# FFN up-projection window pairs: joined hi/lo matmuls through a combined t_lo/t_hi view, two-step evacuation of P1 and C11, and the remaining weight sums moved from GpSimd to VectorE

A Trainium2 kernel in raw Bass, reviewed for correctness before it was run.

## The reference

~~~python
import jax, jax.numpy as jnp
from jax import lax
import numpy as np
D_MODEL = 1024
BATCH = 1
SEQ = 512
DEPTH = 1
N_HEADS = 8
N_KV = 2
GQ = N_HEADS // N_KV
HD = 64
Q_WIDTH = N_HEADS * HD
KV_WIDTH = N_KV * HD
WINDOW = 128
BLK = 128
N_FGROUPS = 4
FG_DIM = 128
F_WIDTH = N_FGROUPS * FG_DIM
N_BUCKETS = 32
MAX_DIST = 128
D_FF = 2816
EPS = 1e-6
NEG = -1e30
IN_WIDTH = Q_WIDTH + 2 * KV_WIDTH + F_WIDTH + 2 * D_MODEL
kernel_name = "hybrid_window_gqa_fnet_gated_macaron"
def _rms(x, g):
    xf = x.astype(jnp.float32)
    y = xf * lax.rsqrt(jnp.mean(xf * xf, axis=-1, keepdims=True) + EPS)
    return (y * g.astype(jnp.float32)).astype(x.dtype)
def _swiglu(h, w_up, w_down):
    gate, up = jnp.split(h @ w_up, 2, axis=-1)
    return (jax.nn.silu(gate) * up) @ w_down
def _t5_bucket_and_rel():
    rel = (np.arange(3 * BLK)[None, :] - BLK) - np.arange(BLK)[:, None]
    half = N_BUCKETS // 2
    max_exact = half // 2
    ret = (rel > 0).astype(np.int32) * half
    n = np.abs(rel)
    n_safe = np.maximum(n, 1).astype(np.float32)
    large = max_exact + (np.log(n_safe / max_exact) / np.log(MAX_DIST / max_exact)
                         * (half - max_exact)).astype(np.int32)
    large = np.minimum(large, half - 1)
    bucket = ret + np.where(n < max_exact, n, large)
    return rel, bucket.astype(np.int32)
def _window_attention(q, k, v, sink, rel_bias):
    B, S = q.shape[0], q.shape[1]
    nb = S // BLK
    qb = q.reshape(B, nb, BLK, N_KV, GQ, HD).astype(jnp.float32)
    pad = ((0, 0), (BLK, BLK), (0, 0))
    kp = jnp.pad(k, pad).reshape(B, nb + 2, BLK, N_KV, HD)
    vp = jnp.pad(v, pad).reshape(B, nb + 2, BLK, N_KV, HD)
    def win(t):
        return jnp.concatenate([t[:, :-2], t[:, 1:-1], t[:, 2:]], axis=2).astype(jnp.float32)
    kw, vw = win(kp), win(vp)
    s = jnp.einsum('bnqkgd,bnjkd->bnkgqj', qb, kw) * (HD ** -0.5)
    rel, bucket = _t5_bucket_and_rel()
    bias = rel_bias.astype(jnp.float32)[bucket]
    bias = jnp.transpose(bias, (2, 0, 1)).reshape(N_KV, GQ, BLK, 3 * BLK)
    key_idx = np.arange(nb)[:, None] * BLK - BLK + np.arange(3 * BLK)[None, :]
    mask = (np.abs(rel) <= WINDOW)[None] & ((key_idx >= 0) & (key_idx < S))[:, None, :]
    mask = jnp.asarray(mask)[None, :, None, None]
    s = jnp.where(mask, s + bias, NEG)
    sk = sink.astype(jnp.float32).reshape(1, 1, N_KV, GQ, 1, 1)
    m = jnp.maximum(s.max(axis=-1, keepdims=True), sk)
    p = jnp.exp(s - m)
    w = p / (p.sum(axis=-1, keepdims=True) + jnp.exp(sk - m))
    o = jnp.einsum('bnkgqj,bnjkd->bnqkgd', w, vw)
    return o.reshape(B, S, Q_WIDTH).astype(q.dtype)
def _fourier_mix(f):
    B, S = f.shape[0], f.shape[1]
    fg = f.astype(jnp.float32).reshape(B, S, N_FGROUPS, FG_DIM)
    y = jnp.fft.fft2(fg, axes=(1, 3), norm="ortho").real
    return y.reshape(B, S, F_WIDTH).astype(f.dtype)
def setup_inputs(seed: int = 0) -> dict:
    key = jax.random.key(seed)
    ks = jax.random.split(key, 20)
    f32 = jnp.float32
    def w(k, shape, fan_in):
        return jax.random.normal(k, shape, f32) * (fan_in ** -0.5)
    def gain(k, shape):
        return 1.0 + 0.02 * jax.random.normal(k, shape, f32)
    return {
        "x": jax.random.normal(ks[0], (BATCH, SEQ, D_MODEL), f32),
        "g_ffn1": gain(ks[1], (DEPTH, D_MODEL)),
        "w_up1": w(ks[2], (DEPTH, D_MODEL, 2 * D_FF), D_MODEL),
        "w_down1": w(ks[3], (DEPTH, D_FF, D_MODEL), D_FF),
        "g_mix": gain(ks[4], (DEPTH, D_MODEL)),
        "w_in": w(ks[5], (DEPTH, D_MODEL, IN_WIDTH), D_MODEL),
        "b_gate": 0.01 * jax.random.normal(ks[6], (DEPTH, 2 * D_MODEL), f32),
        "sink": 0.5 * jax.random.normal(ks[7], (DEPTH, N_HEADS), f32),
        "rel_bias": 0.5 * jax.random.normal(ks[8], (N_BUCKETS, N_HEADS), f32),
        "w_branch_a": w(ks[9], (DEPTH, Q_WIDTH, D_MODEL), Q_WIDTH),
        "w_branch_b": w(ks[10], (DEPTH, F_WIDTH, D_MODEL), F_WIDTH),
        "w_out": w(ks[11], (DEPTH, D_MODEL, D_MODEL), D_MODEL),
        "g_ffn2": gain(ks[12], (DEPTH, D_MODEL)),
        "w_up2": w(ks[13], (DEPTH, D_MODEL, 2 * D_FF), D_MODEL),
        "w_down2": w(ks[14], (DEPTH, D_FF, D_MODEL), D_FF),
        "g_final": gain(ks[15], (D_MODEL,)),
    }
def reference(x, g_ffn1, w_up1, w_down1, g_mix, w_in, b_gate, sink, rel_bias,
              w_branch_a, w_branch_b, w_out, g_ffn2, w_up2, w_down2, g_final):
    o_q = Q_WIDTH
    o_k = o_q + KV_WIDTH
    o_v = o_k + KV_WIDTH
    o_f = o_v + F_WIDTH
    for l in range(DEPTH):
        x = x + 0.5 * _swiglu(_rms(x, g_ffn1[l]), w_up1[l], w_down1[l])
        h = _rms(x, g_mix[l])
        z = h @ w_in[l]
        q, k, v = z[..., :o_q], z[..., o_q:o_k], z[..., o_k:o_v]
        f = z[..., o_v:o_f]
        gates = jax.nn.sigmoid(z[..., o_f:] + b_gate[l])
        gate_a, gate_b = gates[..., :D_MODEL], gates[..., D_MODEL:]
        y_a = _window_attention(q, k, v, sink[l], rel_bias) @ w_branch_a[l]
        y_b = _fourier_mix(f) @ w_branch_b[l]
        x = x + (gate_a * y_a + gate_b * y_b) @ w_out[l]
        x = x + 0.5 * _swiglu(_rms(x, g_ffn2[l]), w_up2[l], w_down2[l])
    return _rms(x, g_final)
_drawn_inputs = setup_inputs
def setup_inputs(seed=0):
    import zlib
    import numpy as np
    out = dict(_drawn_inputs(seed))
    spreads = {}
    factors = {'g_ffn1': 6.11,
     'g_mix': 7.208,
     'b_gate': 64.0,
     'sink': 8.0,
     'g_ffn2': 7.717,
     'g_final': 8.168}
    for name, (base, spread) in spreads.items():
        noise = np.random.default_rng([zlib.crc32(name.encode()), seed]).standard_normal(out[name].shape)
        drawn = base * np.exp(spread * noise) if base else spread * noise
        out[name] = __import__('jax').numpy.asarray(drawn.astype(out[name].dtype))
    for name, factor in factors.items():
        out[name] = (out[name] * factor).astype(out[name].dtype)
    return out
~~~

## The kernel before

This version passed the check below.

Parts that the change does not touch are left out, as marked.

~~~python
from contextlib import ExitStack
import numpy as np
import concourse.bass as bass
from concourse import mybir
F32 = mybir.dt.float32
F32R = mybir.dt.float32r
ACT = mybir.ActivationFunctionType
ALU = mybir.AluOpType
P = 128
SEQ, D_MODEL, D_FF = 512, 1024, 2816
N_HEADS, N_KV, HD = 8, 2, 64
GQ = N_HEADS // N_KV
BLK = WINDOW = 128
N_BUCKETS, MAX_DIST = 32, 128
N_FGROUPS, FG_DIM = 4, 128
Q_WIDTH, KV_WIDTH, F_WIDTH = N_HEADS * HD, N_KV * HD, N_FGROUPS * FG_DIM
EPS, NEG = 1e-6, -1e30
DK = D_MODEL // P
FK = D_FF // P
TB = SEQ // P
SLOTS = 4
BANKS = 4
DOWN_TILES = [list(range(14, 20)), list(range(2, 8)), list(range(8, 14)), [0, 1, 20, 21]]
DOWN_PARTS = [len(tiles) for tiles in DOWN_TILES]
assert sorted(sum(DOWN_TILES, [])) == list(range(FK)) and len(DOWN_PARTS) == SLOTS
DIRECT = 4
VECTOR_SUMS = 2
PAIRS = FK - DIRECT
assert DIRECT % 2 == 0 and PAIRS % 2 == 0
UP_GRANULES = 2 * DIRECT + SLOTS * PAIRS
G_UP = [0, None]
G_DOWN = [UP_GRANULES, None]
G_F = G_DOWN[0] + SLOTS * DK
G_K = G_F + N_FGROUPS
G_V, G_Q = G_K + 1, G_K + 2
G_B = G_Q + GQ
G_A = G_B + 2 * DK
G_OUT = G_A + 2 * DK
G_UP[1] = G_OUT + DK
G_DOWN[1] = G_UP[1] + UP_GRANULES
G_WIN = [g + 2 * DIRECT for g in G_UP]
G_END = G_DOWN[1] + SLOTS * DK
O_UP = [0, None]
O_DOWN = [2 * DIRECT, None]
O_F = O_DOWN[0] + DK
O_K = O_F
O_V, O_Q = O_K + 1, O_K + 2
O_B = O_Q + GQ
O_A = O_B + 2 * DK
O_OUT = O_A + 2 * DK
# ... lines 51 to 53 left out
B_SUM, B_RSTD = [4, 0, 4, 4], [5, 1, 5]
B_F, B_POS, B_COS, B_SIN, B_VT = [4, 5, 6, 7], [4, 5], 6, 7, 3
B_S = 4
B_PT, B_O = [2, 6], 3
B_B = [0, 1, 7]
HALF = SEQ // 2
T_B11, T_2, T_B21, T_4, T_1, T_3, T_B22, T_B12 = range(8)
T_HI_ORDER = [T_B11, T_1, T_B21, T_2, T_4, T_3, T_B22]
T_LO_ORDER = [T_B11, T_2, T_B21, T_4, T_1, T_3, T_B22]
HK = DK // 2
G0, G1, G2, G3 = range(4)
W_X, W_Y = [4, 5], [6, 7]
CONV = [7, 8, 9, 1, 2, 3, 4, 5, 6, 0, 10]
NHALF = SEQ // 2
TP = TB // 2
CH_AT = 2 * TP * NHALF
TABLE = CH_AT + 2 * FG_DIM
C_ALL, S_ODD, S_EVEN = slice(P, P + NHALF + 2), slice(0, P), slice(P + NHALF + 1, 2 * NHALF)
FILL = 8
X_SCALAR = [("h", 0), ("w", 0), ("h", 1), ("c", 0), ("h", 2), ("h", 3), ("h", 4), ("h", 5), ("h", 6), ("h", 7),
            ("w", 1), ("s", 0), ("s", 1), ("s", 2), ("s", 3), ("w", 2), ("w", 3), ("w", 4), ("d", 0), ("w", 5)]
X_VECTOR = [("h", 0), ("w", 0), ("x", 0), ("h", 1), ("h", 2), ("h", 3), ("h", 4), ("h", 5), ("h", 6), ("h", 7),
            ("x", 6), ("w", 1), ("x", 1), ("x", 2), ("x", 3), ("x", 4), ("x", 5), ("x", 7), ("v", 0), ("w", 2),
            ("w", 3), ("w", 4), ("d", 0), ("w", 5)]
NREL = 2 * WINDOW + 1
ROWS = 4 * DK + 2 * DK
# ... lines 80 to 106 left out
MIXER_TENSOR = """
# ... lines 108 to 125 left out
MIXER_SCALAR = """
# ... lines 127 to 135 left out
MIXER_VECTOR = """
# ... lines 137 to 161 left out
def landed(g):
    return 16 * (g // SLOTS + 1 - PAIRS * sum(g >= down for down in G_DOWN))
def window_count(q, group):
    if group == G3:
        return SLOTS * (q + 1) - (q == PAIRS - 1)
# ... lines 167 to 171 left out
def build(nc, io):
# ... lines 173 to 179 left out
    bias_rows = nc.dram_tensor("bias_rows", [N_HEADS, SEQ], F32, kind="Internal").ap()
    with ExitStack() as ctx:
        base = 16512
        at = [base]
        TILE_AT = SEQ * 4
# ... lines 185 to 199 left out
        mx, _, _ = place("mx", [P, 2, GQ], F32)
        negm, _, _ = place("negm", [P, 2, GQ], F32)
        sdiff, _, _ = place("sdiff", [P, 2, GQ], F32)
        psumr, _, _ = place("psumr", [P, 2, GQ], F32)
        esink, _, _ = place("esink", [P, 2, GQ], F32)
        den, _, _ = place("den", [P, 2, GQ], F32)
        rden, _, _ = place("rden", [P, 2, GQ], F32)
        at[0] = (at[0] + TILE_AT - 1) // TILE_AT * TILE_AT
        xT, _, _ = place("xT", [P, DK * SEQ], F32)
        h_hi, h_at, _ = place("h_hi", [P, DK * SEQ], F32R)
        h_lo, _, _ = place("h_lo", [P, DK * SEQ], F32R)
        t_sum, _, _ = place("t_sum", [P, 8, HK, HALF], F32, h_at)
        t_lo, _, _ = place("t_lo", [P, 7, HK, HALF], F32R, h_at)
        raw, _, _ = place("raw", [P, SLOTS, DK, P], F32)
        w_hi, _, _ = place("w_hi", [P, SLOTS, DK, P], F32R)
        w_lo, _, _ = place("w_lo", [P, SLOTS, DK, P], F32R)
        rstd, _, _ = place("rstd", [P, SEQ], F32)
        ssum, ssum_at, _ = place("ssum", [P, SEQ], F32)
        sq, _, _ = place("sq", [P, 2, SEQ], F32)
        p1_t, _, p1_size = place("p1_t", [P, 2, HALF], F32, ssum_at)
        u2_t, _, u2_size = place("u2_t", [P, 2, HALF], F32, ssum_at + p1_size)
        u3_t, _, _ = place("u3_t", [P, HALF], F32, ssum_at + p1_size + u2_size)
# ... lines 222 to 227 left out
        bias_row, br_at, _ = place("bias_row", [N_HEADS, SEQ], F32)
        assert br_at + SEQ * 4 == ua_at + 3 * SEQ * 4
        gate_t, up_t = [ga_t, gb_t], [ua_t, ub_t]
        s_a, _, _ = place("s_a", [P, GQ, 3 * BLK], F32, ssum_at)
        s_b, _, _ = place("s_b", [P, GQ, 3 * BLK], F32, ua_at)
        s_t = [s_a, s_b]
        uv_t, _, _ = place("uv_t", [P, 3, SEQ], F32, ssum_at)
        y_t, _, _ = place("y_t", [P, SEQ], F32)
        rows = y_t
        ident, _, _ = place("ident", [P, P], F32)
        ones_r, _, _ = place("ones_r", [P, P], F32R)
        assert at[0] % (TILE_AT // 2) == 0
        a_hi, act_at, a_size = place("a_hi", [P, FK * SEQ], F32R)
        a_lo, al_at, _ = place("a_lo", [P, FK * SEQ], F32R)
        a_t, _, _ = place("a_t", [P, FK * SEQ], F32, al_at)
        hf_at = al_at + (FK - 2 * DK) * SEQ * 4
        assert FK - 2 * DK >= DIRECT
        hf_hi, _, _ = place("hf_hi", [P, DK * SEQ], F32R, hf_at)
        hf_lo, _, _ = place("hf_lo", [P, DK * SEQ], F32R, hf_at + DK * SEQ * 4)
        t_hi, _, t_size = place("t_hi", [P, 7, HK, HALF], F32R, act_at)
        raw_b, _, raw_size = place("raw_b", [P, SLOTS, DK, P], F32, act_at + t_size)
        assert t_size + raw_size <= a_size
        pair_raw = [raw_b, raw]
        assert at[0] <= nc.sbuf_usable_end, (at[0], nc.sbuf_usable_end)
        act_end = at[0]
        x_rows, _, xr_size = place("x_rows", [P, TB, D_MODEL], F32, act_at)
        gain_rows, gr_at, gr_size = place("gain_rows", [DK, P], F32, h_at)
        table_b, tb_at, tb_size = place("table_b", [N_BUCKETS, N_HEADS], F32, gr_at + gr_size)
        onehot, _, _ = place("onehot", [N_BUCKETS, NREL + 1], F32, tb_at + tb_size)
        here = [act_at]
# ... lines 258 to 283 left out
        banks = [ctx.enter_context(nc.psum_tensor(f"bank{i}", [P, SEQ], F32)) for i in range(8)]
        def sem(name):
            return ctx.enter_context(nc.semaphore(name))
# ... lines 287 to 319 left out
        gain_turned = sem("gain_turned")
        sum_done, rstd_done, v_turned = sem("sum_done"), sem("rstd_done"), sem("v_turned")
        s_done, pt_done, o_done = sem("s_done"), sem("pt_done"), sem("o_done")
        pt_used, last_done = sem("pt_used"), sem("last_done")
        f_done, pos_done, ch_done, y_turned = sem("f_done"), sem("pos_done"), sem("ch_done"), sem("y_turned")
        pair_landed = [sem(f"pair_landed{i}") for i in range(2)]
        normed, t_formed, t_hi_ready, t_lo_ready = sem("normed"), sem("t_formed"), sem("t_hi_ready"), sem("t_lo_ready")
        s13_ready, s2_ready, s4_ready = sem("s13_ready"), sem("s2_ready"), sem("s4_ready")
        p1_done, p1_ready, c11_done, c11_read = sem("p1_done"), sem("p1_ready"), sem("c11_done"), sem("c11_read")
        u2_ready, u3_ready, z_read, c12_ready = sem("u2_ready"), sem("u3_ready"), sem("z_read"), sem("c12_ready")
        gates_ready, win_ready = sem("gates_ready"), sem("win_ready")
        block = ctx.enter_context(nc.Block())
        ov = out[0].rearrange("(t p) d -> p t d", p=P)
        def tile(t, m):
            if isinstance(m, int):
                return t[:, m * SEQ:(m + 1) * SEQ]
            return t[:, bass.ds(m * SEQ, SEQ)]
        def h_of(n):
            return (h_hi, h_lo) if n == NORM_MIX else (hf_hi, hf_lo)
        def z_bank(r, p):
            return (O_DOWN[r] + p) % BANKS
        def pair_slot(r, group):
            return (G_WIN[r] + group) % SLOTS
        def halves(ap):
            return ap.rearrange("p (b t) -> p b t", b=2)
        def x_bank(m):
            return [2, 3, 4, 5, 6, 7, 1, 2][m]
        def uv_of(i):
            return uv_t[:, i, :] if i < 3 else ub_t[:, :]
        def group_of_four(t, slot, kk):
            return t[:, slot, N_FGROUPS * kk:N_FGROUPS * (kk + 1), :].rearrange("p f n -> p (f n)")
        def half_rows(v):
# ... lines 352 to 360 left out
        def _(sp):
            def load(g, dst, src, it=0, n=0):
                if g >= SLOTS or n:
                    sp.wait_ge(w_lo_ready, g - SLOTS + 1 + n * it)
                sp.dma_start(dst, src).then_inc(raw_landed[g % SLOTS], 16)
            def up(r, it, j, n=0):
# ... lines 367 to 370 left out
            def window_loads(r, q, it=0):
                if q == 1:
                    sp.wait_ge(w_lo_ready, G_WIN[r])
                elif q:
                    sp.wait_ge(w_lo_ready, G_WIN[r] + window_count(q - 2, G1) + 1 + 2 * SLOTS * it)
                for a, group, at_, row in ((0, G0, 0, 0), (0, G1, 0, HK), (1, G1, HK, HK), (1, G3, HK, 0)):
                    col = (DIRECT + q) * P + a * D_FF + 2 * P * it
# ... lines 378 to 461 left out
        def _(act):
# ... lines 463 to 512 left out
            def constants():
                act.wait_ge(bias_done, 1)
                copy(consts[:, DK:ROWS], banks[1][:, 0:ROWS - DK]).then_inc(consts_ready, 1)
                act.wait_ge(fills_ready, 3)
                copy(bias_row[:, P - 1:P - 1 + NREL], banks[1][0:N_HEADS, ROWS:ROWS + NREL]).then_inc(row_ready, 1)
                act.wait_ge(consts_ready, 1)
            def x_square(t):
# ... lines 520 to 539 left out
            def silu(r, d):
                act.wait_ge(out_read, O_UP[r] + 2 * d + 1)
                nc.scalar.activation(gate_t[d % 2][:, :], gate_t[d % 2][:, :], ACT.Silu).then_inc(silu_ready, 1)
            def direct_pairs(r):
                if r == 1:
# ... lines 545 to 566 left out
            def t_rounded(r, t):
                act.wait_ge(normed, 2 * HK * r + (HK if t in (T_B11, T_1) else 2 * HK))
                if t in (T_1, T_2, T_4, T_3):
                    act.wait_ge(t_formed, 4 * r + 1 + [T_1, T_2, T_4, T_3].index(t))
                copy(t_hi[:, t, :, :], t_sum[:, t, :, :]).then_inc(t_hi_ready, 1)
            def group_hi(r, q, group, it=0):
                slot = pair_slot(r, group)
                nk = HK if group == G3 else DK
                if group == G0:
                    act.wait_ge(s2_ready, PAIRS * r + q + 1 + 2 * it)
                elif group == G1:
                    act.wait_ge(pair_landed[q % 2], 64 * (PAIRS // 2 * r + q // 2 + 1) + 64 * it)
                elif group == G2:
                    act.wait_ge(s13_ready, 2 * (PAIRS * r + q + 1) + 4 * it)
                else:
                    act.wait_ge(s4_ready, PAIRS * r + q + 1 + 2 * it)
                count = G_WIN[r] + window_count(q, group)
                act.wait_ge(w_used, count - SLOTS + 1 + (1 if q == 1 and group == G0 else 0) + 2 * SLOTS * it)
                copy(w_hi[:, slot, 0:nk, :], pair_raw[q % 2][:, slot, 0:nk, :]).then_inc(w_hi_ready, 1)
            def first_product(r, q, it=0):
                act.wait_ge(p1_done, PAIRS * r + q + 1 + 2 * it)
                if q >= 2:
                    act.wait_ge(u3_ready, PAIRS * r + q - 1 + 2 * it)
                copy(p1_t[:, q % 2, :], banks[W_X[q % 2]][:, 0:HALF]).then_inc(p1_ready, 1)
            def silu_c11(r, q, it=0):
                act.wait_ge(c11_done, PAIRS * r + q + 1 + 2 * it)
                if q == 0:
                    act.wait_ge(product_ready, DIRECT * (r + 1))
                if q >= 2:
                    act.wait_ge(win_ready, PAIRS * r + q - 1 + 2 * it)
                nc.scalar.activation(gate_t[q % 2][:, 0:HALF], banks[W_X[q % 2]][:, 0:HALF],
                                     ACT.Silu).then_inc(c11_read, 1)
            def silu_c12(r, q, it=0):
                act.wait_ge(c12_ready, PAIRS * r + q + 1 + 2 * it)
                nc.scalar.activation(gate_t[q % 2][:, HALF:SEQ], gate_t[q % 2][:, HALF:SEQ],
                                     ACT.Silu).then_inc(gates_ready, 1)
            def pair_frame(r, q, it=0):
                group_hi(r, q, G2, it) if q else None
                first_product(r, q, it)
                group_hi(r, q + 1, G0, it)
# ... lines 607 to 611 left out
            def a_rounded(r, c):
                tiles = slice(2 * c * SEQ, (2 * c + 2) * SEQ)
                if c < 6:
                    act.wait_ge(w_used, G_WIN[r] + window_count(PAIRS - 1, [G0, G0, G1, G1, G2, G2][c]) + 1)
                elif c == 6:
                    act.wait_ge(w_used, G_DOWN[r] + 1)
                else:
                    act.wait_ge(w_lo_ready, G_WIN[r] + window_count(PAIRS - 2, G3) + 1)
                if 2 * c + 1 >= DIRECT:
                    act.wait_ge(win_ready, PAIRS * r + 2 * c + 2 - DIRECT)
                else:
                    act.wait_ge(product_ready, DIRECT * r + 2 * c + 2)
                copy(a_hi[:, tiles], a_t[:, tiles]).then_inc(a_hi_ready, 1)
            def last_pair(r):
                q, g = PAIRS - 1, G_DOWN[r]
# ... lines 627 to 646 left out
            def turned_rows(m, odd):
                act.wait_ge(y_turned, m + 1)
                dst = y_rows[:, :, m * P:(m + 1) * P] if isinstance(m, int) else y_rows[:, :, bass.ds(m * P, P)]
                copy(dst, banks[6 + odd][:, :].rearrange("p (t d) -> p t d", t=TB)).then_inc(y_rows_ready, 1)
            def ffn_down(r, it, first=False, last=False, n=2 * SLOTS):
                for j in range(2):
# ... lines 653 to 817 left out
        def _(dve):
# ... lines 819 to 857 left out
            for piece in X_VECTOR:
                m = piece[1]
                if piece[0] == "h":
                    dve.wait_ge(h_hi_ready, m + 1)
                    vec.scalar_tensor_tensor(out=tile(hf_lo, m), in0=banks[x_bank(m)][:, :], scalar=gain(NORM_FFN1, m),
                                             in1=tile(hf_hi, m).bitcast(F32), op0=ALU.mult,
                                             op1=ALU.subtract).then_inc(h_lo_ready, 1)
                elif piece[0] == "v":
                    dve.wait_ge(consts_ready, 1)
                    dve.wait_ge(rows_squared, TB)
                    vec.tensor_scalar(var[:, :], row_squares[:, :], 1.0 / D_MODEL, EPS, ALU.mult, ALU.add).then_inc(var_ready, 1)
                elif piece[0] == "d":
                    diagonal(NORM_FFN1)
# ... lines 871 to 880 left out
            def up(r, d):
                dve.wait_ge(w_used, G_UP[r] + 2 * d + 2)
                vec.tensor_tensor(up_t[d % 2][:, :], banks[(O_UP[r] + 2 * d + 1) % BANKS][:, :], rstd[:, :],
                                  ALU.mult).then_inc(out_read, 1)
            def swish(r, d):
                dve.wait_ge(out_read, O_UP[r] + 2 * d + 2)
                dve.wait_ge(silu_ready, DIRECT * r + d + 1)
                vec.tensor_tensor(tile(a_t, d), gate_t[d % 2][:, :], up_t[d % 2][:, :],
                                  ALU.mult).then_inc(product_ready, 1)
            def direct_pairs(r):
# ... lines 891 to 920 left out
                t_rest(r, T_B21)
                group_lo(r, 0, G0)
                gate(r, 3)
                t_rest(r, T_4)
                group_lo(r, 0, G1)
                t_rest(r, T_1)
                sums(r, 1)
                up(r, 3)
                group_lo(r, 0, G2)
                t_rest(r, T_3)
                u2(r, 0)
                group_lo(r, 1, G0)
                t_rest(r, T_B22)
                swish(r, 3)
            def normed_h(n, m):
                left, right = (T_B11, T_B12) if m < HK else (T_B21, T_B22)
                dst = t_sum[:, left:right + 1:right - left, m % HK, :]
                vec.scalar_tensor_tensor(out=dst, in0=halves(tile(xT, m)), scalar=gain(n, m), in1=halves(rstd[:, :]),
                                         op0=ALU.mult, op1=ALU.mult).then_inc(normed, 1)
            def t_difference(r, i):
                to, one, two = ((T_1, T_B12, T_B11), (T_2, T_B22, T_1), (T_4, T_B21, T_2), (T_3, T_B22, T_B12))[i]
                dve.wait_ge(normed, 2 * HK * r + (HK if to == T_1 else 2 * HK))
                if i in (1, 2):
                    dve.wait_ge(t_formed, 4 * r + i)
                vec.tensor_tensor(t_sum[:, to, :, :], t_sum[:, one, :, :], t_sum[:, two, :, :],
                                  ALU.subtract).then_inc(t_formed, 1)
            def t_rest(r, t):
                users = {T_B11: 1, T_1: 2, T_2: 3, T_B21: 3, T_4: 3, T_3: 4, T_B22: 4}
                dve.wait_ge(t_formed, 4 * r + users[t])
                dve.wait_ge(t_hi_ready, len(T_HI_ORDER) * r + T_HI_ORDER.index(t) + 1)
                lo(t_lo[:, t, :, :], t_sum[:, t, :, :], t_hi[:, t, :, :]).then_inc(t_lo_ready, 1)
            def sums(r, q, it=0):
                blk = pair_raw[q % 2]
                a11, a22 = blk[:, pair_slot(r, G0), 0:HK, :], blk[:, pair_slot(r, G1), HK:DK, :]
                a21, s13 = blk[:, pair_slot(r, G3), HK:DK, :], blk[:, pair_slot(r, G2), :, :]
                dve.wait_ge(pair_landed[q % 2], 64 * (PAIRS // 2 * r + q // 2 + 1) + 64 * it)
                vec.tensor_tensor(s13[:, HK:DK, :], a11, a21, ALU.subtract).then_inc(s13_ready, 1)
                vec.tensor_tensor(s13[:, 0:HK, :], a21, a22, ALU.add).then_inc(s13_ready, 1)
                if isinstance(it, int) and q < VECTOR_SUMS:
                    a12, s2 = blk[:, pair_slot(r, G1), 0:HK, :], blk[:, pair_slot(r, G0), HK:DK, :]
                    dve.wait_ge(s13_ready, 2 * (PAIRS * r + q) + 1)
                    vec.tensor_tensor(s2, a22, s13[:, HK:DK, :], ALU.subtract).then_inc(s2_ready, 1)
                    dve.wait_ge(s2_ready, PAIRS * r + q + 1)
                    vec.tensor_tensor(blk[:, pair_slot(r, G3), 0:HK, :], a12, s2, ALU.subtract).then_inc(s4_ready, 1)
            def group_lo(r, q, group, it=0):
                slot = pair_slot(r, group)
                nk = HK if group == G3 else DK
                if group == G1:
                    dve.wait_ge(s4_ready, PAIRS * r + q + 1 + 2 * it)
                dve.wait_ge(w_hi_ready, G_WIN[r] + window_count(q, group) + 1 + 2 * SLOTS * it)
                vec.tensor_tensor(w_lo[:, slot, 0:nk, :], pair_raw[q % 2][:, slot, 0:nk, :],
                                  w_hi[:, slot, 0:nk, :].bitcast(F32), ALU.subtract).then_inc(w_lo_ready, 1)
            def u2(r, q, it=0):
                dve.wait_ge(p1_ready, PAIRS * r + q + 1 + 2 * it)
                dve.wait_ge(w_used, G_WIN[r] + window_count(q, G0) + 1 + 2 * SLOTS * it)
                vec.tensor_tensor(u2_t[:, q % 2, :], banks[W_Y[q % 2]][:, 0:HALF], p1_t[:, q % 2, :],
                                  ALU.add).then_inc(u2_ready, 1)
            def c2(r, q, it=0):
                dve.wait_ge(w_used, G_WIN[r] + window_count(q, G2) + 1 + 2 * SLOTS * it)
                vec.tensor_tensor(u3_t[:, :], banks[W_Y[q % 2]][:, 0:HALF], p1_t[:, q % 2, :],
                                  ALU.add).then_inc(u3_ready, 1)
                dve.wait_ge(u3_ready, PAIRS * r + q + 1 + 2 * it)
                vec.tensor_tensor(halves(up_t[q % 2][:, :]), halves(banks[z_bank(r, q % 2)][:, :]),
                                  u3_t[:, :].unsqueeze(1).broadcast_to([P, 2, HALF]), ALU.add).then_inc(z_read, 1)
            def c12(r, q, it=0):
                dve.wait_ge(u2_ready, PAIRS * r + q + 1 + 2 * it)
                dve.wait_ge(w_used, G_WIN[r] + window_count(q, G3) + 1 + (q == PAIRS - 1) + 2 * SLOTS * it)
                vec.tensor_tensor(gate_t[q % 2][:, HALF:SEQ], banks[z_bank(r, q % 2)][:, HALF:SEQ], u2_t[:, q % 2, :],
                                  ALU.add).then_inc(c12_ready, 1)
            def swiglu(r, q, it=0):
                dve.wait_ge(z_read, PAIRS * r + q + 1 + 2 * it)
                dve.wait_ge(gates_ready, PAIRS * r + q + 1 + 2 * it)
                dve.wait_ge(c11_read, PAIRS * r + q + 1 + 2 * it)
                vec.tensor_tensor(tile(a_t, DIRECT + q + 2 * it), gate_t[q % 2][:, :], up_t[q % 2][:, :],
                                  ALU.mult).then_inc(win_ready, 1)
            def pair_frame(r, q, it=0):
                if q:
                    c2(r, q - 1, it)
                    sums(r, q + 1, it)
                    group_lo(r, q, G2, it)
                if q:
                    u2(r, q, it)
                    c12(r, q - 1, it)
                    group_lo(r, q + 1, G0, it)
                group_lo(r, q, G3, it)
                if q:
                    swiglu(r, q - 1, it)
                group_lo(r, q + 1, G1, it)
            def a_rest(r, i):
                tiles = slice(2 * CONV[i] * SEQ, (2 * CONV[i] + 2) * SEQ)
                dve.wait_ge(a_hi_ready, len(CONV) * r + i + 1)
                lo(a_lo[:, tiles], a_t[:, tiles], a_hi[:, tiles]).then_inc(a_lo_ready, 1)
            def last_pair(r):
                q, g = PAIRS - 1, G_DOWN[r]
                c2(r, q - 1)
                group_lo(r, q, G2)
                a_rest(r, 0)
                u2(r, q)
                a_rest(r, 1)
                c12(r, q - 1)
                group_lo(r, q, G3)
                swiglu(r, q - 1)
                split_lo(g)
                a_rest(r, 2)
                c2(r, q)
                a_rest(r, 3)
                split_lo(g + 1)
                for i in (4, 5, 6):
                    a_rest(r, i)
                split_lo(g + 2)
# ... lines 1031 to 1037 left out
            def residual(n, m, o, scale, it=0, per=0):
                vec.scalar_tensor_tensor(out=tile(xT, m), in0=banks[o % BANKS][:, :], scalar=scale, in1=tile(xT, m),
                                         op0=ALU.mult, op1=ALU.add).then_inc(out_read, 1)
            def ffn_down(r, it, last=False, n=2 * SLOTS):
                nrm = NORM_MIX if r == 0 else NORM_FINAL
# ... lines 1043 to 1055 left out
            for r in range(2):
# ... lines 1057 to 1067 left out
                for step in mixer_schedule(MIXER_VECTOR):
# ... lines 1069 to 1193 left out
                    elif kind == "gate_b":
# ... lines 1195 to 1197 left out
                        if pair:
                            dve.wait_ge(out_read, O_B + n - 1)
                        vec.tensor_tensor(gate_t[i][:, :], banks[B_B[n % 3]][:, :], rstd[:, :], ALU.mult).then_inc(out_read, 1)
                    elif kind == "take_b":
                        pair, i = step[1:]
# ... lines 1203 to 1207 left out
                def mix(pair, n=SLOTS):
                    for i in range(2):
# ... lines 1210 to 1212 left out
                        dve.wait_ge(w_used, g + 1 + n * pair)
                        vec.tensor_tensor(gate_t[i][:, :], banks[o % BANKS][:, :], rstd[:, :], ALU.mult).then_inc(out_read, 1)
                        dve.wait_ge(gate_ready, m + (DK + 1))
                        dve.wait_ge(w_used, g + 2 + n * pair)
                        vec.tensor_tensor(up_t[i][:, :], banks[(o + 1) % BANKS][:, :], gate_t[i][:, :],
                                          ALU.mult).then_inc(out_read, 1)
                        dve.wait_ge(out_read, o + 2 + n * pair)
                        vec.tensor_tensor(up_t[i][:, :], up_t[i][:, :], tile(mix_b, m), ALU.add).then_inc(mixed, 1)
                        dve.wait_ge(m_hi_ready, m + 1)
                        lo(tile(m_lo, m), up_t[i][:, :], tile(m_hi, m)).then_inc(m_lo_ready, 1)
# ... lines 1223 to 1232 left out
            for h in range(2):
# ... lines 1234 to 1236 left out
                vec.scalar_tensor_tensor(out=xT[:, tail], in0=banks[last_bank(h)][:, cols], scalar=0.5, in1=xT[:, tail],
                                         op0=ALU.mult, op1=ALU.add).then_inc(last_updated, 1)
                dve.wait_ge(last_updated, h + 1)
                vec.tensor_scalar(gate_t[1][:, cols], xT[:, tail], gain(NORM_FINAL, DK - 1), None,
# ... lines 1241 to 1248 left out
        def _(pool):
            nc.gpsimd.memset(ident[:, :], 0.0).then_inc(ident_ready, 1)
            pool.wait_ge(ident_ready, 1)
            nc.gpsimd.affine_select(out=ident[:, :], in_=ident[:, :], compare_op=ALU.not_equal, fill=1.0, base=0,
                                    pattern=[[-1, P]], channel_multiplier=1).then_inc(ident_ready, 1)
            nc.gpsimd.memset(ones_r[:, :].bitcast(F32), 1.0).then_inc(fills_ready, 1)
            nc.gpsimd.memset(half[:, :], -0.5).then_inc(fills_ready, 1)
            nc.gpsimd.memset(bias_row[:, :], NEG).then_inc(fills_ready, 1)
            pool.wait_ge(fills_ready, 3)
            for n in range(4):
                for m in () if n == NORM_FFN1 else range(1, DK - 1 if n == NORM_FINAL else DK):
                    pool.wait_ge(sq_ready, DK * (n - 1) + m + 1)
                    if m > 1:
                        pool.wait_ge(sum_added, (DK - 1) * (n - 1) + m - 1)
                    nc.gpsimd.tensor_tensor(ssum[:, :], ssum[:, :], sq[:, m % 2, :], ALU.add).then_inc(sum_added, 1)
                for i in range(2 if n == NORM_FINAL else 1):
                    blocks = slice(2 * i, 2 * i + 2) if n == NORM_FINAL else slice(0, TB)
                    pool.wait_ge(var_ready, n + 1 + i)
                    nc.gpsimd.tensor_tensor(rinv[:, blocks], var[:, blocks], half[:, blocks],
                                            ALU.pow).then_inc(rinv_ready, 1)
                if n in (NORM_FFN1, NORM_FFN2):
                    r = 0 if n == NORM_FFN1 else 1
                    for q in range(VECTOR_SUMS, PAIRS):
                        blk = pair_raw[q % 2]
                        a12, a22 = blk[:, pair_slot(r, G1), 0:HK, :], blk[:, pair_slot(r, G1), HK:DK, :]
                        s2, s3 = blk[:, pair_slot(r, G0), HK:DK, :], blk[:, pair_slot(r, G2), HK:DK, :]
                        pool.wait_ge(s13_ready, 2 * (PAIRS * r + q) + 1)
                        nc.gpsimd.tensor_tensor(s2, a22, s3, ALU.subtract).then_inc(s2_ready, 1)
                        pool.wait_ge(s2_ready, PAIRS * r + q + 1)
                        nc.gpsimd.tensor_tensor(blk[:, pair_slot(r, G3), 0:HK, :], a12, s2,
                                                ALU.subtract).then_inc(s4_ready, 1)
        @block.tensor
        def _(pe):
            def passes(out_ap, pairs, lo_ready=None, first=True, last=True):
                for i, (w, x_) in enumerate(pairs):
                    nc.tensor.matmul(out_ap, w[0], x_[0], start=first and i == 0, stop=False)
                    nc.tensor.matmul(out_ap, w[0], x_[1], start=False, stop=False)
                if lo_ready is not None:
                    pe.wait_ge(*lo_ready)
                for i, (w, x_) in enumerate(pairs):
                    mm = nc.tensor.matmul(out_ap, w[1], x_[0], start=False, stop=last and i == len(pairs) - 1)
                return mm
            def granule(g, out_ap, x_parts, first=True, last=True, it=0, n=0, tiles=None, x_ready_at=None, done=True,
                        by_tile=False, between=None):
                s = g % SLOTS
                tiles = tiles if tiles is not None else range(granule_tiles(g))
                pe.wait_ge(w_hi_ready, g + 1 + n * it)
                for i, k in enumerate(tiles):
                    if x_ready_at:
# ... lines 1298 to 1301 left out
                    if by_tile:
                        if i == 0:
                            pe.wait_ge(w_lo_ready, g + 1 + n * it)
                        mm = nc.tensor.matmul(out_ap, w_lo[:, s, k, :], xh, start=False,
                                              stop=last and i == len(tiles) - 1)
                if not by_tile:
                    if between:
                        between()
                    pe.wait_ge(w_lo_ready, g + 1 + n * it)
                for i, k in enumerate(() if by_tile else tiles):
                    mm = nc.tensor.matmul(out_ap, w_lo[:, s, k, :], x_parts(k)[0], start=False,
# ... lines 1313 to 1331 left out
            def spread_factors(n):
                pe.wait_ge(diag_hi_ready, n + 1)
                nc.tensor.matmul(banks[B_RSTD[n]][:, :], ones_r[:, :], diag_hi[:, :], start=True, stop=False)
                pe.wait_ge(diag_lo_ready, n + 1)
                nc.tensor.matmul(banks[B_RSTD[n]][:, :], ones_r[:, :], diag_lo[:, :], start=False, stop=True).then_inc(rstd_done, 1)
            def x_tile(m):
                if m % 2 == 0:
# ... lines 1339 to 1359 left out
            def ffn_up(r, it, first=False, n=SLOTS):
                nrm = NORM_FFN1 if r == 0 else NORM_FFN2
                for j in range(SLOTS):
# ... lines 1363 to 1375 left out
                    if first and r == 1 and j == 1:
                        spread_factors(nrm)
            def product(r, q, it, group, at_, t, out_ap, first=True):
                slot, hi, lo_ = pair_slot(r, group), t_hi[:, t, :, :], t_lo[:, t, :, :]
                ready = G_WIN[r] + window_count(q, group) + 1 + 2 * SLOTS * it
                pe.wait_ge(w_hi_ready, ready)
                if q <= 1 and isinstance(it, int):
                    pe.wait_ge(t_hi_ready, len(T_HI_ORDER) * r + T_HI_ORDER.index(t) + 1)
                    pe.wait_ge(t_lo_ready, len(T_LO_ORDER) * r + T_LO_ORDER.index(t) + 1)
                for k in range(HK):
                    nc.tensor.matmul(out_ap, w_hi[:, slot, at_ + k, :], hi[:, k, :], start=first and k == 0, stop=False,
                                     skip_group_check=not first)
                    nc.tensor.matmul(out_ap, w_hi[:, slot, at_ + k, :], lo_[:, k, :], start=False, stop=False,
                                     skip_group_check=not first)
                pe.wait_ge(w_lo_ready, ready)
                for k in range(HK):
                    mm = nc.tensor.matmul(out_ap, w_lo[:, slot, at_ + k, :], hi[:, k, :], start=False, stop=k == HK - 1, skip_group_check=not first)
                return mm
            def last_product(r, q, it=0):
                pe.wait_ge(z_read, PAIRS * r + q + 1 + 2 * it)
                product(r, q, it, G3, 0, T_B22, banks[z_bank(r, q % 2)][:, HALF:SEQ], first=False).then_inc(w_used, 1)
            def pair_frame(r, q, it=0):
                p = q % 2
                x_ap, y_ap, z = banks[W_X[p]][:, 0:HALF], banks[W_Y[p]][:, 0:HALF], banks[z_bank(r, p)]
                if q >= 2:
                    pe.wait_ge(c11_read, PAIRS * r + q - 1 + 2 * it)
                product(r, q, it, G0, 0, T_B11, x_ap).then_inc(p1_done, 1)
                if q >= 2:
                    pe.wait_ge(u3_ready, PAIRS * r + q - 1 + 2 * it)
                product(r, q, it, G0, HK, T_2, y_ap).then_inc(w_used, 1)
                if q:
                    last_product(r, q - 1, it)
                pe.wait_ge(p1_ready, PAIRS * r + q + 1 + 2 * it)
                product(r, q, it, G1, 0, T_B21, x_ap, first=False).then_inc(c11_done, 1)
                if q >= 2:
                    pe.wait_ge(c12_ready, PAIRS * r + q - 1 + 2 * it)
                elif q == 0:
                    pe.wait_ge(out_read, O_DOWN[r] - 2)
                product(r, q, it, G1, HK, T_4, z[:, 0:HALF]).then_inc(w_used, 1)
                product(r, q, it, G2, 0, T_1, z[:, HALF:SEQ])
                pe.wait_ge(u2_ready, PAIRS * r + q + 1 + 2 * it)
                product(r, q, it, G2, HK, T_3, y_ap, first=False).then_inc(w_used, 1)
            def a_parts(tiles):
                return lambda k: (tile(a_hi, tiles[k]), tile(a_lo, tiles[k]))
# ... lines 1420 to 1454 left out
            nc.tensor.matmul(banks[1][0:N_HEADS, ROWS:ROWS + NREL + 1], table_b[:, :], onehot[:, :], start=True,
                             stop=True).then_inc(bias_done, 1)
            ffn_first(range(0, 1))
            for m in range(2, 6):
# ... lines 1459 to 1672 left out
INPUTS = ["x", "g_ffn1", "w_up1", "w_down1", "g_mix", "w_in", "b_gate", "sink", "rel_bias", "w_branch_a",
          "w_branch_b", "w_out", "g_ffn2", "w_up2", "w_down2", "g_final"]
def kernel(**inputs):
# ... lines 1676 to 1681 left out
    for name, a in host.items():
        arrays[f"in_{name}_dram"] = a
        io[name] = nc.dram_tensor(f"in_{name}_dram", a.shape, mybir.dt.from_np(a.dtype), kind="ExternalInput").ap()
    io["out"] = nc.dram_tensor("out_dram", (1, SEQ, D_MODEL), F32, kind="ExternalOutput").ap()
# ... lines 1686 to 1689 left out
~~~

## The change

For the two Strassen-Winograd products that accumulate in the W_X bank, the high weights now multiply the low and high parts of the activations in one 512-column matmul. The low product lands in one half of the bank and the high product in the other. To make this possible, `h_hi`/`h_lo` move next to `ident`, `ones_r` and the activation area, so that the view `t_both` steps from a `t_lo` tile to its `t_hi` tile with one constant stride. ScalarE copies the first half out and VectorE adds the second, through three new semaphores. The S2 and S4 sums that GpSimd formed for pairs 2 and up are now formed by VectorE.

~~~diff
--- before.py
+++ after.py
@@ -23,9 +23,8 @@
 DOWN_TILES = [list(range(14, 20)), list(range(2, 8)), list(range(8, 14)), [0, 1, 20, 21]]
 DOWN_PARTS = [len(tiles) for tiles in DOWN_TILES]
 assert sorted(sum(DOWN_TILES, [])) == list(range(FK)) and len(DOWN_PARTS) == SLOTS
 DIRECT = 4
-VECTOR_SUMS = 2
 PAIRS = FK - DIRECT
 assert DIRECT % 2 == 0 and PAIRS % 2 == 0
 UP_GRANULES = 2 * DIRECT + SLOTS * PAIRS
 G_UP = [0, None]
@@ -205,12 +204,8 @@
         den, _, _ = place("den", [P, 2, GQ], F32)
         rden, _, _ = place("rden", [P, 2, GQ], F32)
         at[0] = (at[0] + TILE_AT - 1) // TILE_AT * TILE_AT
         xT, _, _ = place("xT", [P, DK * SEQ], F32)
-        h_hi, h_at, _ = place("h_hi", [P, DK * SEQ], F32R)
-        h_lo, _, _ = place("h_lo", [P, DK * SEQ], F32R)
-        t_sum, _, _ = place("t_sum", [P, 8, HK, HALF], F32, h_at)
-        t_lo, _, _ = place("t_lo", [P, 7, HK, HALF], F32R, h_at)
         raw, _, _ = place("raw", [P, SLOTS, DK, P], F32)
         w_hi, _, _ = place("w_hi", [P, SLOTS, DK, P], F32R)
         w_lo, _, _ = place("w_lo", [P, SLOTS, DK, P], F32R)
         rstd, _, _ = place("rstd", [P, SEQ], F32)
@@ -233,8 +228,12 @@
         s_t = [s_a, s_b]
         uv_t, _, _ = place("uv_t", [P, 3, SEQ], F32, ssum_at)
         y_t, _, _ = place("y_t", [P, SEQ], F32)
         rows = y_t
+        h_hi, h_at, _ = place("h_hi", [P, DK * SEQ], F32R)
+        h_lo, _, _ = place("h_lo", [P, DK * SEQ], F32R)
+        t_sum, _, _ = place("t_sum", [P, 8, HK, HALF], F32, h_at)
+        t_lo, _, _ = place("t_lo", [P, 7, HK, HALF], F32R, h_at)
         ident, _, _ = place("ident", [P, P], F32)
         ones_r, _, _ = place("ones_r", [P, P], F32R)
         assert at[0] % (TILE_AT // 2) == 0
         a_hi, act_at, a_size = place("a_hi", [P, FK * SEQ], F32R)
@@ -244,8 +243,10 @@
         assert FK - 2 * DK >= DIRECT
         hf_hi, _, _ = place("hf_hi", [P, DK * SEQ], F32R, hf_at)
         hf_lo, _, _ = place("hf_lo", [P, DK * SEQ], F32R, hf_at + DK * SEQ * 4)
         t_hi, _, t_size = place("t_hi", [P, 7, HK, HALF], F32R, act_at)
+        t_both, _, _ = place("t_both", [P, 2, DK * HK + 1, HALF], F32R, h_at)
+        assert act_at - h_at == (DK * HK + 1) * HALF * 4 and h_at % TILE_AT == 0
         raw_b, _, raw_size = place("raw_b", [P, SLOTS, DK, P], F32, act_at + t_size)
         assert t_size + raw_size <= a_size
         pair_raw = [raw_b, raw]
         assert at[0] <= nc.sbuf_usable_end, (at[0], nc.sbuf_usable_end)
@@ -325,8 +326,9 @@
         pair_landed = [sem(f"pair_landed{i}") for i in range(2)]
         normed, t_formed, t_hi_ready, t_lo_ready = sem("normed"), sem("t_formed"), sem("t_hi_ready"), sem("t_lo_ready")
         s13_ready, s2_ready, s4_ready = sem("s13_ready"), sem("s2_ready"), sem("s4_ready")
         p1_done, p1_ready, c11_done, c11_read = sem("p1_done"), sem("p1_ready"), sem("c11_done"), sem("c11_read")
+        p1_copied, c11_copied, c11_added = sem("p1_copied"), sem("c11_copied"), sem("c11_added")
         u2_ready, u3_ready, z_read, c12_ready = sem("u2_ready"), sem("u3_ready"), sem("z_read"), sem("c12_ready")
         gates_ready, win_ready = sem("gates_ready"), sem("win_ready")
         block = ctx.enter_context(nc.Block())
         ov = out[0].rearrange("(t p) d -> p t d", p=P)
@@ -586,16 +588,18 @@
             def first_product(r, q, it=0):
                 act.wait_ge(p1_done, PAIRS * r + q + 1 + 2 * it)
                 if q >= 2:
                     act.wait_ge(u3_ready, PAIRS * r + q - 1 + 2 * it)
-                copy(p1_t[:, q % 2, :], banks[W_X[q % 2]][:, 0:HALF]).then_inc(p1_ready, 1)
+                copy(p1_t[:, q % 2, :], banks[W_X[q % 2]][:, 0:HALF]).then_inc(p1_copied, 1)
             def silu_c11(r, q, it=0):
                 act.wait_ge(c11_done, PAIRS * r + q + 1 + 2 * it)
                 if q == 0:
                     act.wait_ge(product_ready, DIRECT * (r + 1))
                 if q >= 2:
                     act.wait_ge(win_ready, PAIRS * r + q - 1 + 2 * it)
-                nc.scalar.activation(gate_t[q % 2][:, 0:HALF], banks[W_X[q % 2]][:, 0:HALF],
+                copy(gate_t[q % 2][:, 0:HALF], banks[W_X[q % 2]][:, 0:HALF]).then_inc(c11_copied, 1)
+                act.wait_ge(c11_added, PAIRS * r + q + 1 + 2 * it)
+                nc.scalar.activation(gate_t[q % 2][:, 0:HALF], gate_t[q % 2][:, 0:HALF],
                                      ACT.Silu).then_inc(c11_read, 1)
             def silu_c12(r, q, it=0):
                 act.wait_ge(c12_ready, PAIRS * r + q + 1 + 2 * it)
                 nc.scalar.activation(gate_t[q % 2][:, HALF:SEQ], gate_t[q % 2][:, HALF:SEQ],
@@ -926,13 +930,14 @@
                 t_rest(r, T_1)
                 sums(r, 1)
                 up(r, 3)
                 group_lo(r, 0, G2)
+                p1(r, 0)
                 t_rest(r, T_3)
                 u2(r, 0)
                 group_lo(r, 1, G0)
+                swish(r, 3)
                 t_rest(r, T_B22)
-                swish(r, 3)
             def normed_h(n, m):
                 left, right = (T_B11, T_B12) if m < HK else (T_B21, T_B22)
                 dst = t_sum[:, left:right + 1:right - left, m % HK, :]
                 vec.scalar_tensor_tensor(out=dst, in0=halves(tile(xT, m)), scalar=gain(n, m), in1=halves(rstd[:, :]),
@@ -955,22 +960,29 @@
                 a21, s13 = blk[:, pair_slot(r, G3), HK:DK, :], blk[:, pair_slot(r, G2), :, :]
                 dve.wait_ge(pair_landed[q % 2], 64 * (PAIRS // 2 * r + q // 2 + 1) + 64 * it)
                 vec.tensor_tensor(s13[:, HK:DK, :], a11, a21, ALU.subtract).then_inc(s13_ready, 1)
                 vec.tensor_tensor(s13[:, 0:HK, :], a21, a22, ALU.add).then_inc(s13_ready, 1)
-                if isinstance(it, int) and q < VECTOR_SUMS:
-                    a12, s2 = blk[:, pair_slot(r, G1), 0:HK, :], blk[:, pair_slot(r, G0), HK:DK, :]
-                    dve.wait_ge(s13_ready, 2 * (PAIRS * r + q) + 1)
-                    vec.tensor_tensor(s2, a22, s13[:, HK:DK, :], ALU.subtract).then_inc(s2_ready, 1)
-                    dve.wait_ge(s2_ready, PAIRS * r + q + 1)
-                    vec.tensor_tensor(blk[:, pair_slot(r, G3), 0:HK, :], a12, s2, ALU.subtract).then_inc(s4_ready, 1)
+                a12, s2 = blk[:, pair_slot(r, G1), 0:HK, :], blk[:, pair_slot(r, G0), HK:DK, :]
+                dve.wait_ge(s13_ready, 2 * (PAIRS * r + q) + 1 + 4 * it)
+                vec.tensor_tensor(s2, a22, s13[:, HK:DK, :], ALU.subtract).then_inc(s2_ready, 1)
+                dve.wait_ge(s2_ready, PAIRS * r + q + 1 + 2 * it)
+                vec.tensor_tensor(blk[:, pair_slot(r, G3), 0:HK, :], a12, s2, ALU.subtract).then_inc(s4_ready, 1)
             def group_lo(r, q, group, it=0):
                 slot = pair_slot(r, group)
                 nk = HK if group == G3 else DK
                 if group == G1:
                     dve.wait_ge(s4_ready, PAIRS * r + q + 1 + 2 * it)
                 dve.wait_ge(w_hi_ready, G_WIN[r] + window_count(q, group) + 1 + 2 * SLOTS * it)
                 vec.tensor_tensor(w_lo[:, slot, 0:nk, :], pair_raw[q % 2][:, slot, 0:nk, :],
                                   w_hi[:, slot, 0:nk, :].bitcast(F32), ALU.subtract).then_inc(w_lo_ready, 1)
+            def p1(r, q, it=0):
+                dve.wait_ge(p1_copied, PAIRS * r + q + 1 + 2 * it)
+                vec.tensor_tensor(p1_t[:, q % 2, :], banks[W_X[q % 2]][:, HALF:SEQ], p1_t[:, q % 2, :],
+                                  ALU.add).then_inc(p1_ready, 1)
+            def c11(r, q, it=0):
+                dve.wait_ge(c11_copied, PAIRS * r + q + 1 + 2 * it)
+                vec.tensor_tensor(gate_t[q % 2][:, 0:HALF], banks[W_X[q % 2]][:, HALF:SEQ], gate_t[q % 2][:, 0:HALF],
+                                  ALU.add).then_inc(c11_added, 1)
             def u2(r, q, it=0):
                 dve.wait_ge(p1_ready, PAIRS * r + q + 1 + 2 * it)
                 dve.wait_ge(w_used, G_WIN[r] + window_count(q, G0) + 1 + 2 * SLOTS * it)
                 vec.tensor_tensor(u2_t[:, q % 2, :], banks[W_Y[q % 2]][:, 0:HALF], p1_t[:, q % 2, :],
@@ -995,14 +1007,15 @@
                                   ALU.mult).then_inc(win_ready, 1)
             def pair_frame(r, q, it=0):
                 if q:
                     c2(r, q - 1, it)
+                    p1(r, q, it)
                     sums(r, q + 1, it)
                     group_lo(r, q, G2, it)
-                if q:
                     u2(r, q, it)
                     c12(r, q - 1, it)
                     group_lo(r, q + 1, G0, it)
+                c11(r, q, it)
                 group_lo(r, q, G3, it)
                 if q:
                     swiglu(r, q - 1, it)
                 group_lo(r, q + 1, G1, it)
@@ -1012,13 +1025,15 @@
                 lo(a_lo[:, tiles], a_t[:, tiles], a_hi[:, tiles]).then_inc(a_lo_ready, 1)
             def last_pair(r):
                 q, g = PAIRS - 1, G_DOWN[r]
                 c2(r, q - 1)
+                p1(r, q)
                 group_lo(r, q, G2)
                 a_rest(r, 0)
                 u2(r, q)
                 a_rest(r, 1)
                 c12(r, q - 1)
+                c11(r, q)
                 group_lo(r, q, G3)
                 swiglu(r, q - 1)
                 split_lo(g)
                 a_rest(r, 2)
@@ -1265,19 +1280,8 @@
                     blocks = slice(2 * i, 2 * i + 2) if n == NORM_FINAL else slice(0, TB)
                     pool.wait_ge(var_ready, n + 1 + i)
                     nc.gpsimd.tensor_tensor(rinv[:, blocks], var[:, blocks], half[:, blocks],
                                             ALU.pow).then_inc(rinv_ready, 1)
-                if n in (NORM_FFN1, NORM_FFN2):
-                    r = 0 if n == NORM_FFN1 else 1
-                    for q in range(VECTOR_SUMS, PAIRS):
-                        blk = pair_raw[q % 2]
-                        a12, a22 = blk[:, pair_slot(r, G1), 0:HK, :], blk[:, pair_slot(r, G1), HK:DK, :]
-                        s2, s3 = blk[:, pair_slot(r, G0), HK:DK, :], blk[:, pair_slot(r, G2), HK:DK, :]
-                        pool.wait_ge(s13_ready, 2 * (PAIRS * r + q) + 1)
-                        nc.gpsimd.tensor_tensor(s2, a22, s3, ALU.subtract).then_inc(s2_ready, 1)
-                        pool.wait_ge(s2_ready, PAIRS * r + q + 1)
-                        nc.gpsimd.tensor_tensor(blk[:, pair_slot(r, G3), 0:HK, :], a12, s2,
-                                                ALU.subtract).then_inc(s4_ready, 1)
         @block.tensor
         def _(pe):
             def passes(out_ap, pairs, lo_ready=None, first=True, last=True):
                 for i, (w, x_) in enumerate(pairs):
@@ -1390,24 +1394,40 @@
                 pe.wait_ge(w_lo_ready, ready)
                 for k in range(HK):
                     mm = nc.tensor.matmul(out_ap, w_lo[:, slot, at_ + k, :], hi[:, k, :], start=False, stop=k == HK - 1, skip_group_check=not first)
                 return mm
+            def joined(r, q, it, group, t, bank, first=True):
+                slot, both = pair_slot(r, group), halves(bank)
+                ready = G_WIN[r] + window_count(q, group) + 1 + 2 * SLOTS * it
+                pe.wait_ge(w_hi_ready, ready)
+                if q <= 1 and isinstance(it, int):
+                    pe.wait_ge(t_hi_ready, len(T_HI_ORDER) * r + T_HI_ORDER.index(t) + 1)
+                    pe.wait_ge(t_lo_ready, len(T_LO_ORDER) * r + T_LO_ORDER.index(t) + 1)
+                for k in range(HK - 1):
+                    nc.tensor.matmul(both, w_hi[:, slot, k, :], t_both[:, :, HK * t + k, :], start=first and k == 0,
+                                     stop=False, skip_group_check=not first)
+                pe.wait_ge(w_lo_ready, ready)
+                for k in range(HK):
+                    nc.tensor.matmul(both[:, 1, :], w_lo[:, slot, k, :], t_hi[:, t, k, :], start=False, stop=False,
+                                     skip_group_check=not first)
+                return nc.tensor.matmul(both, w_hi[:, slot, HK - 1, :], t_both[:, :, HK * t + HK - 1, :], start=False,
+                                        stop=True, skip_group_check=not first)
             def last_product(r, q, it=0):
                 pe.wait_ge(z_read, PAIRS * r + q + 1 + 2 * it)
                 product(r, q, it, G3, 0, T_B22, banks[z_bank(r, q % 2)][:, HALF:SEQ], first=False).then_inc(w_used, 1)
             def pair_frame(r, q, it=0):
                 p = q % 2
-                x_ap, y_ap, z = banks[W_X[p]][:, 0:HALF], banks[W_Y[p]][:, 0:HALF], banks[z_bank(r, p)]
+                x_ap, y_ap, z = banks[W_X[p]][:, :], banks[W_Y[p]][:, 0:HALF], banks[z_bank(r, p)]
                 if q >= 2:
-                    pe.wait_ge(c11_read, PAIRS * r + q - 1 + 2 * it)
-                product(r, q, it, G0, 0, T_B11, x_ap).then_inc(p1_done, 1)
+                    pe.wait_ge(c11_added, PAIRS * r + q - 1 + 2 * it)
+                joined(r, q, it, G0, T_B11, x_ap).then_inc(p1_done, 1)
                 if q >= 2:
                     pe.wait_ge(u3_ready, PAIRS * r + q - 1 + 2 * it)
                 product(r, q, it, G0, HK, T_2, y_ap).then_inc(w_used, 1)
                 if q:
                     last_product(r, q - 1, it)
                 pe.wait_ge(p1_ready, PAIRS * r + q + 1 + 2 * it)
-                product(r, q, it, G1, 0, T_B21, x_ap, first=False).then_inc(c11_done, 1)
+                joined(r, q, it, G1, T_B21, x_ap, first=False).then_inc(c11_done, 1)
                 if q >= 2:
                     pe.wait_ge(c12_ready, PAIRS * r + q - 1 + 2 * it)
                 elif q == 0:
                     pe.wait_ge(out_read, O_DOWN[r] - 2)
~~~

## The check

The check is the build for the chip, then a run in the instruction-level simulator with its race detector on. The run must end, and the outputs must be finite and agree with the reference within bounds. The ways it can end:

A. it passes
B. a data race: two accesses to the same memory (SBUF, PSUM or DRAM) that nothing orders, a PSUM bank conflict among them
C. a semaphore race: a wait that different increments can meet, or an increment or clear that is not ordered with a wait and can change what the wait sees
D. deadlock or hang: instructions wait on each other for ever, whether the build finds the cycle, the simulator stops, or the run times out
E. NaN or inf turns up in an output or on the way
F. wrong values: finite, but they differ from the reference by more than the check allows
G. a read of memory that was never written or still holds another tile's data, or an access out of bounds
H. the build refuses the kernel: no space, an operand or instruction that the hardware rules do not allow, or a check of the builder such as low-precision accumulation
I. the chip stops the program with an error

## The review, before the run

**Layout.** `h_hi` and `h_lo` take 32768 bytes per partition, and `ident` plus `ones_r` take 1024. So `act_at - h_at` is 33792 = (8·4+1)·256·4, as the new assert demands. `t_both[:, 0, HK*t+k]` is `t_lo[t, k]` and `t_both[:, 1, HK*t+k]` is `t_hi[t, k]`. Only t = 0 and t = 2 are used, so the padding row is never read. The visible buffers that advance `at[0]` between its rounding up to `TILE_AT` and `h_hi` are multiples of 2048, and the order of the other buffers is kept.

**Products.** Half 0 collects w_hi·t_lo. Half 1 collects w_hi·t_hi plus w_lo·t_hi. Together they are the same three terms as before, over all four k: three in the first loop and the fourth in the closing matmul.

**PSUM bits.** The first matmul has `start` over all 512 columns, so every written bit is set before the half-width `w_lo` matmuls accumulate. The closing matmul covers the whole bank with `stop=True`. The B21 product has `start=False` and adds to both halves. No other start hits that bank in between, since z uses banks 0–3 and W_Y uses 6 and 7. The output is 512 fp32, exactly one bank.

**P1.** The chain is PE `p1_done`, ACT copy, `p1_copied`, DVE add, `p1_ready`, and then PE's second product and `u2`. ACT and DVE therefore never read the bank together, and PE writes it only after both. `first_product` still waits for `u3_ready` of pair q-2 where its argument `q` is 2 or more.

**C11.** The chain is `c11_done`, ACT copy, `c11_copied`, DVE add, `c11_added`, in-place Silu, `c11_read`. PE reuses the bank on `c11_added >= PAIRS*r + q - 1 + 2*it`, which is the count after pair q-2, and that covers ACT's earlier read too. In `silu_c11`, `product_ready` (at `q == 0`) or `win_ready` (at `q >= 2`) guards `gate_t` before the copy.

**Sums.** The s13 wait, `2*(PAIRS*r+q)+1+4*it`, matches two increments per pair with the loop advancing two pairs. `s2_ready` advances 2 per trip. The overwritten G0, G2 and G3 slots were last read by `group_lo` of pair q-2, after ACT's `w_hi_ready` and before the `u3_ready` that DVE itself waits for in `c2` ahead of these sums. `group_lo(G1)` still waits for `s4_ready` before SP may reload.

**Deadlock, ordinary frame.** DVE's `p1(q)` needs `first_product(q)`. That follows `group_hi(q, G2)`, which needs sums formed in frame q-1. `group_lo(q+1, G0)` needs `group_hi(q+1, G0)`, which ACT visibly issues right after `first_product` and which needs `sums(q+1)`, earlier on DVE. `c11(q)` needs PE's second product, whose G1 low weights come from frame q-1. Even if ACT does G3 of this pair or G1 of the next before `silu_c11`, those need `s4_ready`, `pair_landed` and `w_used` counts that are reached without `c11(q)`.

**Deadlock, start.** `p1(r, 0)` precedes `t_rest(T_3)`, but joined G0 needs only T_B11. `group_hi(1, G0)` needs the T_2 product, already rounded, and the `s2_ready` of `sums(r, 1)`, earlier on DVE. Moving `swish(r, 3)` earlier only releases `silu_c11(0)` sooner.

**Least trusted: `last_pair`.** DVE runs `a_rest` 0 and 1 before `c11(q)`, while ACT now blocks inside `silu_c11`. If ACT issued `silu_c11(17)` before the second `a_rounded`, the two would wait on each other. ACT's order there is not shown. By timing, `a_rest(1)` precedes `c12(16)`, and that result is ready before `c11_done(17)`, so the natural ACT order has the rounding first. PE's last pair must also go through `pair_frame`; a separate copy using `product` would leave half 1 stale.

**Smaller doubts.** The race detector must treat the strided `t_both` read exactly rather than as a box; the strided `normed_h` write sets a precedent. `t_both` is an F32R handle that is only read, yet its bytes are written through `t_lo` and `t_hi`. The group checker must accept the half-bank matmul within the open group.

Banks 4 and 5 carry norm and mixer work between the FFNs. Whole-bank reads there were already ordered against the old half-bank writes.

Chances: A 0.74, B 0.05, C 0.01, D 0.08, E 0.01, F 0.04, G 0.01, H 0.05, I 0.01

Forecast: A

## The result

The version read memory that it had not written, or went out of bounds.

~~~text
RuntimeError: Attempt to read data for sbuf tensor t_both_97 (id: 54) accessed memory that's potentially conflicting with
  - t_lo_88 (line 187, 
~~~

## The repair

A later version passed the same check. Against the failing version:

~~~diff
--- before.py
+++ after.py
@@ -226,32 +226,32 @@
         s_a, _, _ = place("s_a", [P, GQ, 3 * BLK], F32, ssum_at)
         s_b, _, _ = place("s_b", [P, GQ, 3 * BLK], F32, ua_at)
         s_t = [s_a, s_b]
         uv_t, _, _ = place("uv_t", [P, 3, SEQ], F32, ssum_at)
         y_t, _, _ = place("y_t", [P, SEQ], F32)
         rows = y_t
         h_hi, h_at, _ = place("h_hi", [P, DK * SEQ], F32R)
         h_lo, _, _ = place("h_lo", [P, DK * SEQ], F32R)
         t_sum, _, _ = place("t_sum", [P, 8, HK, HALF], F32, h_at)
-        t_lo, _, _ = place("t_lo", [P, 7, HK, HALF], F32R, h_at)
         ident, _, _ = place("ident", [P, P], F32)
         ones_r, _, _ = place("ones_r", [P, P], F32R)
         assert at[0] % (TILE_AT // 2) == 0
         a_hi, act_at, a_size = place("a_hi", [P, FK * SEQ], F32R)
         a_lo, al_at, _ = place("a_lo", [P, FK * SEQ], F32R)
         a_t, _, _ = place("a_t", [P, FK * SEQ], F32, al_at)
         hf_at = al_at + (FK - 2 * DK) * SEQ * 4
         assert FK - 2 * DK >= DIRECT
         hf_hi, _, _ = place("hf_hi", [P, DK * SEQ], F32R, hf_at)
         hf_lo, _, _ = place("hf_lo", [P, DK * SEQ], F32R, hf_at + DK * SEQ * 4)
-        t_hi, _, t_size = place("t_hi", [P, 7, HK, HALF], F32R, act_at)
-        t_both, _, _ = place("t_both", [P, 2, DK * HK + 1, HALF], F32R, h_at)
-        assert act_at - h_at == (DK * HK + 1) * HALF * 4 and h_at % TILE_AT == 0
+        t_both, _, _ = place("t_both", [P, 2, (act_at - h_at) // (HALF * 4), HALF], F32R, h_at)
+        assert (act_at - h_at) % (HALF * 4) == 0 and h_at % TILE_AT == 0
+        t_lo, t_hi = (t_both[:, i, 0:7 * HK, :].rearrange("p (t k) n -> p t k n", k=HK) for i in range(2))
+        t_size = 7 * HK * HALF * 4
         raw_b, _, raw_size = place("raw_b", [P, SLOTS, DK, P], F32, act_at + t_size)
         assert t_size + raw_size <= a_size
         pair_raw = [raw_b, raw]
         assert at[0] <= nc.sbuf_usable_end, (at[0], nc.sbuf_usable_end)
         act_end = at[0]
         x_rows, _, xr_size = place("x_rows", [P, TB, D_MODEL], F32, act_at)
         gain_rows, gr_at, gr_size = place("gain_rows", [DK, P], F32, h_at)
         table_b, tb_at, tb_size = place("table_b", [N_BUCKETS, N_HEADS], F32, gr_at + gr_size)
         onehot, _, _ = place("onehot", [N_BUCKETS, NREL + 1], F32, tb_at + tb_size)
~~~

## Which parts matter

Each of these was run through the same check:

- only the part of the repair at lines 246 to 248 (from `t_hi, _, t_size = place("t_hi", [P, 7, HK, HALF], F32R, act_at)`) of the failing version: passed the check

## Why

**The fault.** The change adds a third handle over bytes that two other handles write:

`t_both, _, _ = place("t_both", [P, 2, DK * HK + 1, HALF], F32R, h_at)`

`t_lo` is a separate `place` at `h_at`, and `t_hi` is a separate `place` at `act_at`. In the code shown, the values that the matmuls need are written through these two (`t_sum` also overlays the bytes of `t_lo`, and is written earlier). ScalarE writes `copy(t_hi[:, t, :, :], t_sum[:, t, :, :])`. VectorE writes `lo(t_lo[:, t, :, :], t_sum[:, t, :, :], t_hi[:, t, :, :])`. No shown instruction writes through `t_both`.

The only shown readers of `t_both` are the matmuls in `joined`, with the operand `t_both[:, :, HK * t + k, :]`. For `T_B11` (t = 0) and k = 0, half 0 of that operand is the first 1024 bytes of `t_lo`, and half 1 is the first 1024 bytes of `t_hi`. The waits on `t_hi_ready` and `t_lo_ready` have passed by then, so both halves hold finished data.

The simulator nevertheless counts those bytes as belonging to the handle that wrote them. Here their read under another handle, `t_both`, is refused: "Attempt to read data for sbuf tensor t_both_97 (id: 54) accessed memory that's potentially conflicting with - t_lo_88". In code order the first such read is the k = 0 matmul of the first `joined(r, q, it, G0, T_B11, x_ap)`. The message does not name the instruction.

**The addresses were right.** `act_at - h_at` is 33 · 256 · 4 = 33792 bytes, which is the stride of the second dimension of `t_both`. The fault lies in which handle names the bytes, not in where the read lands.

**The repair.** It keeps `t_both` as the one handle and makes the other two names views of it:

`t_lo, t_hi = (t_both[:, i, 0:7 * HK, :].rearrange("p (t k) n -> p t k n", k=HK) for i in range(2))`

ScalarE and VectorE now write through `t_both`, so the matmuls read bytes that their own handle wrote. The run of the part at lines 246 to 248 alone passed, so those lines decide.

Within that part the aliasing line does the work:
- The row count `(act_at - h_at) // (HALF * 4)` is again 33.
- The looser assert admits the same layout.
- `t_size = 7 * HK * HALF * 4` replaces the size that the deleted `place` of `t_hi` returned.

Deleting the earlier `t_lo` `place` is tidying. The part-run kept that line, with its name bound again later, and passed.

No address, instruction order or semaphore changes in the shown repair. It gives the checker a consistent owner and does not alter the data that reach the matmul.

**What the passing run also rules out.** `ident` and `ones_r` fill the last row of half 0 of `t_both`, between the `t_lo` and the `t_hi` bytes. If the checker judged the strided read as one solid box, the repaired read would overlap their bytes as well. The repaired version passed, so a box reading does not explain the message.

**Not settled.** The message is cut off, so whether `t_hi` was listed too is unknown. The checker's exact rule is not printed. "line 187" falls among the lines left out, probably in the `place` helper.

## On a chip

Probably no harm: the slices of `t_both` that the matmuls read address exactly the bytes of the matching `t_lo` and `t_hi` tiles, and the matmuls of pairs 0 and 1 wait on `t_hi_ready` and `t_lo_ready`, with later pairs behind them on the same engine. The Trainium skill's page "SBUF — State Buffer" describes an engine operand as one start address with step and count pairs, which carries no tensor identity, and the stride of 33 · 256 = 8448 elements is below the 32768 that the page shows failing the 16-bit field. This rests on that page and on the code's arithmetic; no chip run is shown.

## The review in hindsight

The review found the cause and then set it aside. Under "Smaller doubts" it wrote: "`t_both` is an F32R handle that is only read, yet its bytes are written through `t_lo` and `t_hi`." That is the failure, yet letter G received 0.01 and the forecast was A. The unchecked assumption was that matching addresses were enough for a read to be accepted.

The code held a comparison that would have raised the weight of this doubt. The other overlays whose accesses are shown read bytes through the handle that wrote them. `t_sum` is read as `t_sum` until `lo` writes the same bytes as `t_lo`, and `a_t` and `a_lo` follow the same pattern. Where the same data are read under another dtype, the code uses a view of the same handle, as in `w_hi[:, slot, 0:nk, :].bitcast(F32)`. `t_both` is a new handle to which the change gives readers and no writer.

The neighbouring doubt about strided reads was answered with "the strided `normed_h` write sets a precedent". That concerns the shape of an access, not who owns the bytes.

The rest held up. The layout arithmetic, the evacuation chains and the semaphore counts are untouched by the repair, and the repaired version passed. The `last_pair` order, named as least trusted, was not the fault.

## What to carry to other kernels

When a change adds a new placed tensor over bytes that other tensors own, list the writers and readers of each handle. Here the simulator refused a read of bytes through a placed tensor other than the one that wrote them, although the addresses were right and the waits were in place. To read two buffers with one access pattern, place one tensor over the whole range and make the parts views of it, so that writes and reads go through the same handle.
